# A change to a kernel

A Trainium2 kernel in raw Bass. Each change is traced through the code before it is run; then its result is given, and at the end why.

## The inputs

From the reference program:

~~~python
D_MODEL = 2048
BATCH = 1
SEQ = 512
DEPTH = 1
HEAD_DIM = 128
HEADS_PER_GROUP = 4
DILATED_GROUPS = ((128, 1), (512, 4), (2048, 16))
N_ATTN_HEADS = HEADS_PER_GROUP * len(DILATED_GROUPS)
ATTN_WIDTH = N_ATTN_HEADS * HEAD_DIM
ATTN_OUT_WIDTH = HEADS_PER_GROUP * HEAD_DIM
ATTN_BLOCK = 128
ROPE_THETA = 10000.0
CONV_CHANNELS = D_MODEL // 2
CONV_WIDTH = 31
N_BRANCHES = 2
IN_SPLITS = [ATTN_WIDTH, 2 * ATTN_WIDTH, 3 * ATTN_WIDTH, 3 * ATTN_WIDTH + 2 * CONV_CHANNELS]
IN_COLS = 3 * ATTN_WIDTH + 2 * CONV_CHANNELS + N_BRANCHES * D_MODEL
PEER_HEADS = 8
PEER_N_KEYS = 128
PEER_N_EXPERTS = PEER_N_KEYS * PEER_N_KEYS
PEER_QUERY_DIM = 256
PEER_HALF = PEER_QUERY_DIM // 2
PEER_TOPK = 16
PEER_CHUNK = 128
NORM_EPS = 1e-6
MASK_VALUE = -1e30
kernel_name = 'hybrid_dilated_conformer_peer_block'
_drawn_inputs = setup_inputs
def setup_inputs(seed: int = 0) -> dict:
    key = jax.random.key(seed)
    ks = jax.random.split(key, 20)
    f32 = jnp.float32
    D = D_MODEL
    nrm = lambda k, shape, scale: jax.random.normal(k, shape, f32) * scale
    return {
        'x': nrm(ks[0], (BATCH, SEQ, D), 1.0),
        'c': nrm(ks[1], (BATCH, D), 1.0),
        'positions': (jnp.arange(SEQ, dtype=jnp.int32)[None, :]
                      + jax.random.randint(ks[2], (BATCH, 1), 0, 4096, dtype=jnp.int32)),
        'ada_w': nrm(ks[3], (DEPTH, D, 6 * D), 0.5 * D ** -0.5),
        'ada_b': nrm(ks[4], (DEPTH, 6 * D), 0.01),
        'norm_gains': 1.0 + nrm(ks[5], (DEPTH, 4, D), 0.05),
        'w_in': nrm(ks[6], (DEPTH, D, IN_COLS), D ** -0.5),
        'w_attn_o': nrm(ks[7], (DEPTH, ATTN_OUT_WIDTH, D), ATTN_OUT_WIDTH ** -0.5),
        'conv_w': nrm(ks[8], (DEPTH, CONV_WIDTH, 1, CONV_CHANNELS), CONV_WIDTH ** -0.5),
        'conv_b': nrm(ks[9], (DEPTH, CONV_CHANNELS), 0.01),
        'conv_ln_g': 1.0 + nrm(ks[10], (DEPTH, CONV_CHANNELS), 0.05),
        'conv_ln_b': nrm(ks[11], (DEPTH, CONV_CHANNELS), 0.01),
        'w_conv_o': nrm(ks[12], (DEPTH, CONV_CHANNELS, D), CONV_CHANNELS ** -0.5),
        'w_out': nrm(ks[13], (DEPTH, D, D), D ** -0.5),
        'peer_w_q': nrm(ks[14], (DEPTH, D, PEER_HEADS * PEER_QUERY_DIM), D ** -0.5),
        'peer_sub_keys': nrm(ks[15], (DEPTH, PEER_HEADS, 2, PEER_N_KEYS, PEER_HALF), PEER_HALF ** -0.5),
        'peer_down': nrm(ks[16], (DEPTH, PEER_N_EXPERTS, D), D ** -0.5),
        'peer_up': nrm(ks[17], (DEPTH, PEER_N_EXPERTS, D), (PEER_HEADS * PEER_TOPK) ** -0.5),
    }
def setup_inputs(seed=0):
    import zlib
    import numpy as np
    out = dict(_drawn_inputs(seed))
    spreads = {}
    factors = {'conv_ln_b': 3.607}
    for name, (base, spread) in spreads.items():
        noise = np.random.default_rng([zlib.crc32(name.encode()), seed]).standard_normal(out[name].shape)
        drawn = base * np.exp(spread * noise) if base else spread * noise
        out[name] = __import__('jax').numpy.asarray(drawn.astype(out[name].dtype))
    for name, factor in factors.items():
        out[name] = (out[name] * factor).astype(out[name].dtype)
    return out
~~~

## The kernel

This version passes the check below. Parts that the changes do not touch are left out, as marked.

~~~python
import concourse.bass as bass
from concourse import mybir
from contextlib import ExitStack
import itertools
D = 2048
S = 512
P = 128
DH = 128
HG = 4
NG = 3
DILATIONS = (1, 4, 16)
AW = NG * HG * DH
# ... lines 13 to 15 left out
PH = 8
TK = 16
# ... lines 18 to 21 left out
SCALE = float(DH) ** -0.5
# ... lines 23 to 34 left out
GROUPS = TT * 4
BLOCKS = GROUPS * 32
LAG = 24
UP_LAG = 22
WIDE = 168
END = BLOCKS + 64
ROUTE, STRIDE = 36, 23
# ... lines 42 to 48 left out
C_M0 = C_IOTA + TK
# ... lines 50 to 73 left out
            done[c, kind, i], act[c, kind, i], dve[c, kind, i] = d, a, v
            d += 4
            if kind in ("ao", "co", "x"):
                v += 4
            else:
                a += 4
    return done, act, dve
DONE, ATOOK, VTOOK = tail_counts()
def chunk_ends():
    out, plain = [], 0
    for c in range(len(TAIL)):
        for kind, i, k in tail_groups(c):
            for _ in range(k - 1):
                plain += 1
                out.append((False, plain))
            if k:
                out.append((True, DONE[c, kind, i] + 4))
    return out
ENDS = chunk_ends()
def tail_chunks(c):
    return sum(k for _, _, k in tail_groups(c))
TAIL_END = DONE[1, "sc2", 3] + 4
def block_pace():
    work = [k * (12 if kind in ("ga", "gc", "co", "out") else 6 if kind == "ao" else 9 if kind == "x" else 4) / max(k, 1)
            for kind, _, k in tail_groups(1) for _ in range(k)][:-28]
    out = [round(128 * at / sum(work)) for at in itertools.accumulate(work)]
    out += 4 * [128] + [129, 130, 131, 132, 133, 135, 136, 138]
    return out + [138 + 3 * (i + 1) // 2 for i in range(16)]
PACE = block_pace()
def slot_table(count, change, few, more):
    table, fills, last = [], {}, {}
    for b in range(count):
        s = b % few if b < change else (b - change) % more
        table.append((s, fills.get(s, 0), last.get(s)))
# ... lines 108 to 113 stand in the diff
T_KB = (0, 8, 16, 24, 96)
T_SLOT = slot_table(tail_chunks(0) + tail_chunks(1), tail_chunks(0), len(T_KB), 3)
def low_counts():
    on_dve = {(2, 2), (2, 3), (3, 0), (3, 1)}
    for g in range(NG):
        on_dve |= {(5 + 3 * g, 2), (5 + 3 * g, 3), (6 + 3 * g, 0), (6 + 3 * g, 1), (6 + 3 * g, 2)}
    count, n = {}, [0, 0]
    for chunk in itertools.product(range(13), range(4)):
        n[chunk in on_dve] += 1
        count[chunk] = n[chunk in on_dve]
    return on_dve, count
LOW_ON_DVE, LOW_COUNT = low_counts()
EARLY = (3, 4, 7, 10)
class Steps:
    def __init__(self, eng, sem):
        self.eng, self.sem, self.n = eng, sem, 0
    def did(self, ins):
        ins.then_inc(self.sem, 1)
        self.n += 1
        return self.n
    def seen(self, value):
        self.eng.wait_ge(self.sem, value)
    def link(self, ins):
        self.seen(self.did(ins))
def block_kernel(nc, x, ada_w, ada_rows, w_in, w_attn_o, w_conv_o, w_out, w_q, down, up, keysT, pos, small, const, out):
    fp32 = mybir.dt.float32
    fp32r = mybir.dt.float32r
    i32 = mybir.dt.int32
    u32 = mybir.dt.uint32
    ALU = mybir.AluOpType
    ACT = mybir.ActivationFunctionType
    AX = mybir.AxisListType.X
    ctx = ExitStack()
    with ctx:
        def sem(name):
            return ctx.enter_context(nc.semaphore(name))
# ... lines 150 to 156 left out
        def view(kb, *dims):
            size = 1
            for d in dims:
                size *= d
            where, start = (front, int(kb * KB)) if kb < FRONT else (back, int(kb * KB) - FRONT * KB)
            a = where[:, start:start + size]
            if len(dims) == 2:
                return a.rearrange("p (a b) -> p a b", a=dims[0])
            if len(dims) == 3:
                return a.rearrange("p (a b c) -> p a b c", a=dims[0], b=dims[1])
            return a
# ... lines 168 to 220 left out
        same = cst[:, C_SEL:C_SEL + P]
# ... lines 222 to 226 left out
        iota = cst[:, C_IOTA:C_IOTA + TK]
        sc_w = sml[:, S_CW:S_CW + CO * CW].rearrange("p (c j) -> p c j", c=CO)
        gain = sml[:, S_GAIN:S_GAIN + 4 * KT].rearrange("p (g k) -> p g k", g=4)
        adab = sml[:, S_ADAB:S_ADAB + 6 * KT].rearrange("p (g k) -> p g k", g=6)
        tring = [view(kb, 4, NT) for kb in T_KB]
        x_row = [view(kb, D) for kb in T_KB]
        hT = view(32, KT, S)
        mixT = view(112, KT, S)
        ada_ring = [view(64 + 8 * s, D) for s in range(4)]
        acc = [view(169 + 8 * s, D) for s in range(2)]
        sgc = view(185, HG, S)
        sqt = view(185, HG, S - P)
        keys = [view(104, KT, P), view(169, KT, P)]
        sc = [view(kb, KT, P) for kb in (169, 144, 152, 160)]
        row = view(191, S - P)
        h2r = view(177, D)
        diag = view(24, 32, 32)
        g3r = view(28, NT)
        zs = view(30, NT)
        d_row = [view(kb, D) for kb in D_KB]
        u_row = [view(kb, D) for kb in U_KB]
        M = 193 + C_M0 / KB
        hot = view(M, 4 * TK, TK)
        idx4 = view(M + 4, 2, P).bitcast(u32)
        cand = view(202.5, 2, TK * TK)
        gate4 = view(204.5, 2, P)
        gate = view(205.5, PH, TK)
# ... lines 254 to 259 stand in the diff
        top = view(207.5, 2, TK)
        topi = view(207.625, 2, TK).bitcast(u32)
        den = view(202.4, 2)
        rden = view(202.42, 2)
        zq = view(202.44, 4)
        pre = view(202.1, 2, TK)
        gel = view(202.225, 2, TK)
        actv = view(201.5, 2, TK)
        scr_o = nc.dram_tensor("attn_parts", [NG, S, OW], fp32, kind="Internal").ap()
        consts_in = sem("consts_in")
        pos_in = sem("pos_in")
        x_in = [sem(f"x_in{t}") for t in range(TT)]
        ada_in = [sem(f"ada_in{s}") for s in range(4)]
        ada_used = sem("ada_used")
        ada_summed = sem("ada_summed")
        shift_copied = sem("shift_copied")
        ada2_in = [sem(f"ada2_in{s}") for s in range(4)]
        ada2_used = sem("ada2_used")
        early_in = [sem(f"early_in{s}") for s in range(4)]
        early_used = sem("early_used")
        early_done = sem("early_done")
        early_read = sem("early_read")
        w_in_sem = [sem(f"w_in{s}") for s in range(4)]
        w_used = sem("w_used")
        w_high_done, w_low_done, w_low_dve = sem("w_high_done"), sem("w_low_done"), sem("w_low_dve")
        h_high = sem("h_high")
        csil_ready = sem("csil_ready")
# ... lines 287 to 314 left out
        attnT_done = sem("attnT_done")
        attnT_ready = sem("attnT_ready")
        conv_ready = sem("conv_ready")
        lnsum_done = sem("lnsum_done")
        ln_centred = sem("ln_centred")
        ln_sq = sem("ln_sq")
        lnsq_done = sem("lnsq_done")
        ln_var = sem("ln_var")
        ln_std_ready = sem("ln_std_ready")
        ln_norm = sem("ln_norm")
        convT_ready = sem("convT_ready")
        h_joined = sem("h_joined")
        t_in = [sem(f"t_in{s}") for s in range(len(T_KB))]
        t_used = sem("t_used")
        g_done = sem("g_done")
        act_took = sem("act_took")
        dve_took = sem("dve_took")
        mix_ready = sem("mix_ready")
        adaT_done = sem("adaT_done")
        modc_ready = sem("modc_ready")
        sqs_used = sem("sqs_used")
        sq2_ready = sem("sq2_ready")
        ss_done = sem("ss_done")
        std2_ready = sem("std2_ready")
        h2n_ready = sem("h2n_ready")
        h2_ready = sem("h2_ready")
        keys_in = sem("keys_in")
# ... lines 342 to 347 stand in the diff
        g3_done = sem("g3_done")
        g3_ready = sem("g3_ready")
        h2r_done = sem("h2r_done")
        h2r_ready = sem("h2r_ready")
        dots_done = sem("dots_done")
        gelu_ready = sem("gelu_ready")
        act_ready = sem("act_ready")
        diag_ready = sem("diag_ready")
        u_used = sem("u_used")
        zsq_ready = sem("zsq_ready")
        zss_done = sem("zss_done")
        zstd_ready = sem("zstd_ready")
        x2r_done = sem("x2r_done")
        z_read = sem("z_read")
# ... lines 362 to 367 stand in the diff
            def ada_load(q):
                for i in range(4):
                    for j in range(2):
                        n = 8 * q + 2 * i + j
                        if n >= 4:
                            sp.wait_ge((ada_used, ada_summed)[j], n // 2 - 1)
                        c0 = (1 - j) * D + q * NT
                        nc.sync.dma_start(first_ada[n % 4], ada_w[c0 // NT, i]).then_inc(ada_in[n % 4], 16)
            def chunk(s, c0):
                nc.sync.dma_start(ring[s], w_in[c0 // NT, s]).then_inc(w_in_sem[s], 16)
            def early_load(G, half):
                phase = EARLY.index(G)
                j, q = phase // 2, 2 * (phase % 2) + half
                for i in range(4):
                    n = 8 * phase + 4 * half + i
                    if n >= 4:
                        sp.wait_ge(early_used, n - 3)
                    nc.sync.dma_start(early_ada[phase][i], ada_w[4 * (2 + j) + q, i]).then_inc(early_in[i], 16)
            def w_load(c0, G):
                for s in range(4):
                    if G - 1 in EARLY and s == 0:
                        if G - 1 == EARLY[1]:
                            sp.wait_ge(glu_ready, 8)
                        if G - 1 > EARLY[1]:
                            heads = HG * ((G - 5) // 3)
                            sp.wait_ge(pv_done, heads)
                            sp.wait_ge(z_ready, heads)
                        early_load(G - 1, 0)
                    if s < 3:
                        sp.wait_ge(w_used, 3 * (G - 1) + s + 1)
                    else:
                        sp.wait_ge(proj_done, 4 * G)
                    chunk(s, c0)
                    if G - 1 in EARLY and s == 0:
                        early_load(G - 1, 1)
            for q in range(4):
                ada_load(q)
                chunk(q, GLU0 + CC)
            w_load(GLU0, 1)
            w_load(GLU0 + CC + NT, 2)
            w_load(GLU0 + NT, 3)
            for g in range(NG):
                for part in range(3):
                    w_load(g * NT + part * AW, 4 + 3 * g + part)
            at = 0
            def put(dst, src):
                nonlocal at
                s, _, prev = T_SLOT[at]
                if prev is not None:
                    whole, value = ENDS[prev]
                    sp.wait_ge(g_done if whole else t_used, value)
                nc.sync.dma_start(dst[s], src).then_inc(t_in[s], 16)
                at += 1
            def rows(w, group, s):
                put([r[:, 0:w.shape[3], :] for r in tring], w[group, s])
            def stores(J):
                sp.wait_ge(out_ready, J + 1)
                r0 = 32 * J
                for c in range(4):
                    nc.sync.dma_start(out[r0:r0 + 32, c * NT:(c + 1) * NT], zs[32 * c:32 * c + 32, :]).then_inc(out_stored, 16)
            stored = 0
            def behind(c):
                nonlocal stored
                if c == 1:
                    i = at - tail_chunks(0) - 7
                    while i >= 0 and 32 * stored + 62 <= PACE[i]:
                        stores(stored)
                        stored += 1
            sp.wait_ge(proj_done, 52)
            nc.sync.dma_start(keys[0].rearrange("p k c -> p (k c)"), keysT).then_inc(keys_in, 16)
            for c, (t0, n) in enumerate(TAIL):
                for cg in range(4):
                    for s in range(4):
                        rows(w_in, GATE0 // NT + cg, s)
                        behind(c)
                    for s in range(4):
                        rows(w_in, GATE0 // NT + 4 + cg, s)
                        behind(c)
                    for s in range(2):
                        rows(w_attn_o, cg, s)
# ... lines 448 to 451 left out
                if c == 1:
                    sp.wait_ge(routed, 4)
# ... lines 454 to 467 left out
                stores(J)
            sp.wait_ge(out_stored, 64 * GROUPS)
        @block.gpsimd
        def _(pool):
            def low(G, s):
                pool.wait_ge(w_high_done, 4 * G + s + 1)
                nc.gpsimd.tensor_tensor(wl[s], ring[s], wh[s % 2].bitcast(fp32), ALU.subtract).then_inc(w_low_done, 1)
            for s in range(4):
                low(0, s)
                for k in range(4 * s, 4 * s + 4):
                    pool.wait_ge(h_high, k + 1)
                    nc.gpsimd.tensor_tensor(x_low[:, k, :], h_tmp[k % 2], x_high[:, k, :].bitcast(fp32),
                                            ALU.subtract).then_inc(hT_ready, 1)
            for G in range(1, 13):
                for s in range(4):
                    if (G, s) not in LOW_ON_DVE:
                        low(G, s)
            pool.wait_ge(h_joined, 4)
            for n in range(2 * KT):
                if n >= 4:
                    pool.wait_ge(ada2_used, n - 3)
                j, i = 2 + n // KT, n % KT
                nc.gpsimd.dma_start(ada_ring[n % 4], ada_rows[i * P:(i + 1) * P, (j - 2) * D:(j - 1) * D]).then_inc(ada2_in[n % 4], 16)
            def gather(table, row_, b, into):
                t, c = b // 128, b % 128
                nc.gpsimd.indirect_dma_start(
# ... lines 494 to 503 stand in the diff
                        pool.wait_ge(dots_done, prev + 1)
                    if i == WIDE:
                        pool.wait_ge(g_done, TAIL_END)
                    gather(down, d_row[s], i, d_in[s])
                b = i - UP_LAG
                if b >= 0:
                    s, _, prev = U_SLOT[b]
                    if prev is not None:
                        pool.wait_ge(u_used, prev + 1)
                    if b == WIDE:
                        pool.wait_ge(g_done, TAIL_END)
                    gather(up, u_row[s], b, u_in[s])
        @block.tensor
        def _(pe):
            def mm(o, a, b, start, stop):
                return nc.tensor.matmul(o, a, b, start=start, stop=stop)
            pe.wait_ge(consts_in, 32)
            def transpose_x(k):
                if k >= 3:
                    pe.wait_ge(h_high, k - 2)
                for t in range(TT):
                    ins = nc.tensor.transpose(ps[:, k % 3, t * P:(t + 1) * P], xt[:, t, k * P:(k + 1) * P], ident)
                ins.then_inc(xT_done, 1)
            def columns(bank, at, sums, count):
                for k in range(count):
                    ins = mm(ps[:, bank, at + k:at + k + 1], sums[:, k * P:(k + 1) * P], ones[:, 0:1], True, True)
                return ins
            def product(o, a_high, a_low, b_high, b_low, start, stop):
                mm(o, a_high, b_high, start, False)
                mm(o, a_high, b_low, False, False)
                return mm(o, a_low, b_high, False, stop)
            def split_ready(G, s):
                pe.wait_ge(w_low_dve if (G, s) in LOW_ON_DVE else w_low_done, LOW_COUNT[G, s])
            def project_chunk(G, half, s):
                split_ready(G, s)
                for m in range(4):
                    cols = slice(m * P, (m + 1) * P)
                    for k in range(4):
                        ins = product(ps[:, 4 * half + m, :], wh[s % 2][:, k, cols], wl[s][:, k, cols],
                                      x_high[:, 4 * s + k, :], x_low[:, 4 * s + k, :],
                                      s == 0 and k == 0, s == 3 and k == 3)
# ... lines 545 to 576 left out
            def shift_rows(q, i):
# ... lines 578 to 581 left out
                for kk in range(4):
                    ins = mm(ps[32 * kk:32 * kk + 32, 3, :], csil[:, 4 * i + kk:4 * i + kk + 1].to_broadcast([P, 32]),
# ... lines 584 to 612 left out
            for g, dil in enumerate(DILATIONS):
# ... lines 614 to 651 left out
                def values(h):
# ... lines 653 to 665 left out
                for h in range(HG):
                    turn(h)
                    values(h)
# ... lines 669 to 696 left out
            def g3_rows():
                pe.wait_ge(modc_ready, 3)
                for kb in range(4):
                    for c in range(4):
                        ins = mm(ps[32 * c:32 * c + 32, 7, kb * P:(kb + 1) * P],
                                 modc[:, 3, 4 * c + kb:4 * c + kb + 1].to_broadcast([P, 32]), ident, True, True)
# ... lines 703 to 715 left out
            def weighted_rows(b):
                s, fills, _ = U_SLOT[b]
# ... lines 718 to 725 left out
                ins.then_inc(u_used, 1)
# ... lines 727 to 738 left out
            def retrieve(upto):
                nonlocal pos_
                while pos_ < upto:
                    b = pos_
                    if b % 32 == 0 and b < BLOCKS:
                        for i in range(4):
                            h2_quarter(b // 32, i)
                    if 0 <= b - LAG < BLOCKS:
                        weighted_rows(b - LAG)
# ... lines 748 to 754 left out
            def chunk_in():
                s, fills, _ = T_SLOT[chunk_at]
                pe.wait_ge(t_in[s], 16 * (fills + 1))
                return s
            def chunk_out(c):
                nonlocal chunk_at
                chunk_at += 1
                if c == 1:
                    retrieve(PACE[chunk_at - 1 - tail_chunks(0)])
            def tail(c):
                t0, n = TAIL[c]
                tok = slice(t0, t0 + n)
                def group(chunks, per, src, place, free, base, between=None, tok=tok, behind=None):
                    n = tok.stop - tok.start
                    for s in range(chunks):
                        r = tring[chunk_in()]
                        for m in range(4):
# ... lines 772 to 776 left out
                            if s == chunks - 1:
                                ins.then_inc(g_done, 1)
                        if s < chunks - 1:
                            ins.then_inc(t_used, 1)
# ... lines 781 to 787 left out
                def squares(buf, count, first, last):
                    for i in range(count):
                        ins = mm(ps[:, 6, 0:n], ones, buf[:, i, 0:n], first and i == 0, last and i == count - 1)
                    return ins
                for cg in range(4):
                    if cg:
                        group(4, 4, hT, plain, dve_took, VTOOK[c, "co", cg - 1])
                    elif c == 0:
# ... lines 796 to 827 left out
                for t in range(t0 // P, (t0 + n) // P):
                    r = x_row[chunk_in()]
                    for m in range(4):
# ... lines 831 to 834 left out
                        ins.then_inc(g_done, 1)
# ... lines 836 to 842 left out
                for go, q0, qn in QUERIES[c]:
                    for i in range(4):
                        def scores():
                            for m in range(4):
# ... lines 847 to 849 left out
                                ins.then_inc(g_done, 1)
# ... lines 851 to 853 left out
                        elif go:
# ... lines 855 to 864 left out
        def _(act):
# ... lines 866 to 869 left out
            nc.scalar.dma_start(cosT.bitcast(i32), pos[0:1, :].to_broadcast([P, S])).then_inc(pos_in, 16)
# ... lines 871 to 913 left out
            for g in range(NG):
                W0 = 0 if g == 0 else P
                more = g < NG - 1
                if more:
# ... lines 918 to 923 left out
                if more:
# ... lines 925 to 952 left out
                if more:
# ... lines 954 to 978 left out
            def gate_exp(t, n):
                act.wait_ge(gap2_ready, 4 * t + n + 1)
                g_ = gate[:, 2 * n:2 * n + 2, :]
                A(g_, g_, ACT.Exp).then_inc(exp2_ready, 1)
# ... lines 983 to 991 left out
            def block_weights(b):
# ... lines 993 to 995 left out
                if b >= 32:
                    act.wait_ge(u_used, b - 31)
                A(diag[:, b % 32, :], same[:, 0:32], ACT.Copy, scale=actv[:, n % 2, b % 16:b % 16 + 1]).then_inc(diag_ready, 1)
            def z_squares(J):
                act.wait_ge(u_used, 32 * (J + 1))
# ... lines 1001 to 1007 left out
            def retrieve(upto):
                nonlocal pos_
                while pos_ < upto:
                    b = pos_
                    if b % 32 == 0 and b < BLOCKS:
                        h2_quarters(b // 32)
                    unit = b // 16 - 1
                    if 0 <= 16 * unit < BLOCKS:
# ... lines 1016 to 1025 left out
                    t, at = b // 128 + 1, b % 128 - ROUTE - 16
                    if 2 <= t < TT and at >= 0 and at % STRIDE == 0 and at < 4 * STRIDE:
                        gate_exp(t, at // STRIDE)
                    pos_ += 1
            chunk_at = 0
            def passed(c, chunks):
                nonlocal chunk_at
                chunk_at += chunks
                if c == 1:
                    retrieve(PACE[chunk_at - 1 - tail_chunks(0)])
            def tail(c):
                t0, n = TAIL[c]
                tok = slice(t0, t0 + n)
                for cg in range(4):
# ... lines 1040 to 1042 left out
                    for m in range(4):
                        act.wait_ge(g_done, DONE[c, "ga", cg] + m + 1)
# ... lines 1045 to 1048 left out
                    for m in range(4):
                        act.wait_ge(g_done, DONE[c, "gc", cg] + m + 1)
                        if c or cg:
                            act.wait_ge(mix_ready, 16 * c + 4 * cg)
                        elif m == 0:
# ... lines 1054 to 1059 left out
                for i in range(4):
                    passed(c, 3)
                    for m in range(4):
                        act.wait_ge(g_done, DONE[c, "out", i] + m + 1)
# ... lines 1064 to 1083 left out
                for go, q0, qn in QUERIES[c]:
                    for i in range(4):
                        passed(c, 3)
                        for m in range(4):
                            act.wait_ge(g_done, DONE[c, "q" + go, i] + m + 1)
                            if m == 0 and i:
                                act.wait_ge(g_done, DONE[c, "sc" + go, i - 1] + 4)
                            elif m == 0 and go:
                                act.wait_ge(g_done, DONE[c, "sc", 3] + 4)
                            A(sqt[:, m, 0:qn], ps[:, m, 0:qn], ACT.Copy).then_inc(act_took, 1)
                        for m in range(4):
                            act.wait_ge(g_done, DONE[c, "sc" + go, i] + m + 1)
# ... lines 1096 to 1110 left out
        def _(dve):
# ... lines 1112 to 1117 left out
            st.link(V.tensor_scalar(rt2, rt1, 1.0 / TWO_PI, ROUND, ALU.mult, ALU.add))
            st.link(V.tensor_scalar(rt2, rt2, ROUND, None, ALU.subtract))
            for c in (PI_C1, PI_C2, PI_C3):
                st.link(V.scalar_tensor_tensor(rt1, rt2, -c, rt1, ALU.mult, ALU.add))
            st.link(V.tensor_scalar(rt2, rt1, TWO_PI / 4, None, ALU.add))
            st.link(V.tensor_scalar(cosT, rt2, TWO_PI / 2, -TWO_PI, ALU.is_gt, ALU.mult))
            st.link(V.tensor_tensor(rt2, rt2, cosT, ALU.add))
# ... lines 1125 to 1132 left out
            for q in range(4):
                for i in range(4):
                    n = 8 * q + 2 * i
                    dve.wait_ge(ada_in[n % 4], 16 * (n // 4 + 1))
                    for kk in range(4):
                        total, part = first_sum[0], first_ada[n % 4][:, kk, :]
                        weight = csil[:, 4 * i + kk:4 * i + kk + 1]
                        if i == 0 and kk == 0:
                            ins = V.tensor_scalar(total, part, weight, None, ALU.mult)
                        else:
# ... lines 1143 to 1146 left out
                            ins = V.scalar_tensor_tensor(total, part, weight, total, ALU.mult, ALU.add)
# ... lines 1148 to 1157 left out
                st.link(V.tensor_tensor(colA[:, ks], ps[:, 3, 0:4], adab[:, 1, ks], ALU.add))
                st.link(V.scalar_tensor_tensor(colA[:, ks], colA[:, ks], 1.0, gain[:, 0, ks], ALU.add, ALU.mult))
                V.tensor_tensor(colB[:, ks], ps[:, 3, 4:8], adab[:, 0, ks], ALU.add).then_inc(ab_ready, 1)
# ... lines 1161 to 1166 left out
            def conv_pair(c0, lows, early=None):
# ... lines 1168 to 1170 left out
                for j in range(1, CW):
                    for c in (c0, c0 + 1):
                        total, tap, src = conv_sum[c - c0], sc_w[:, c, j:j + 1], u[:, c, j:j + S]
                        if j == 1:
                            last[c] = st.did(V.tensor_scalar(total, src, tap, sml[:, S_CB + c:S_CB + c + 1], ALU.mult, ALU.add))
                        else:
                            st.seen(last[c])
                            last[c] = st.did(V.scalar_tensor_tensor(total, src, tap, total, ALU.mult, ALU.add))
# ... lines 1179 to 1182 left out
                for c in (c0, c0 + 1):
                    st.seen(last[c])
                    V.scalar_tensor_tensor(cv[:, c, :], cv[:, c, :], sc_w[:, c, 0:1], conv_sum[c - c0],
                                           ALU.mult, ALU.add).then_inc(conv_ready, 1)
            def early_condition(G):
                phase = EARLY.index(G)
                for half in range(2):
# ... lines 1190 to 1193 left out
                    for i in range(4):
                        n = 8 * phase + 4 * half + i
                        dve.wait_ge(early_in[i], 16 * (n // 4 + 1))
                        for k in range(4):
                            part, weight = early_ada[phase][i][:, k, :], csil[:, 4 * i + k:4 * i + k + 1]
                            total = early_sum[half]
                            if i == 0 and k == 0:
                                ins = V.tensor_scalar(total, part, weight, None, ALU.mult)
                            else:
# ... lines 1203 to 1206 left out
                                ins = V.scalar_tensor_tensor(total, part, weight, total, ALU.mult, ALU.add)
# ... lines 1208 to 1211 left out
            def early_modulation(G, bank):
# ... lines 1213 to 1215 left out
                V.tensor_tensor(modc[:, j, ks], ps[:, bank, 0:8], adab[:, 2 + j, ks], ALU.add).then_inc(early_read, 1)
# ... lines 1217 to 1226 left out
            def rope(dst, g, h, bank, n):
# ... lines 1228 to 1234 left out
                if dil == 1:
                    ins = V.tensor_tensor(o, rt1, rt2, ALU.add)
                else:
                    ins = V.tensor_tensor(o.rearrange("p (r l) -> p l r", r=TT), rt1.rearrange("p (l r) -> p l r", r=TT),
                                          rt2.rearrange("p (l r) -> p l r", r=TT), ALU.add)
# ... lines 1240 to 1242 left out
            for g in range(NG):
                W0 = 0 if g == 0 else P
                early_condition(4 + 3 * g)
                for part, dst in ((0, q_sb), (1, k_sb)):
                    for h in range(HG):
                        n = 8 * g + 4 * part + h
                        if n:
                            dve.wait_ge(rope_ready, n)
                        rope(dst, g, h, 4 * (1 - part) + h, 16 + 12 * g + 4 * part + h + 1)
                    if part == 0:
                        conv_pair(2 * g + 2, {2: (5 + 3 * g, 2), 9: (5 + 3 * g, 3), 15: (6 + 3 * g, 0), 22: (6 + 3 * g, 1),
                                                29: (6 + 3 * g, 2)}, 4 + 3 * g)
                for h in range(HG):
# ... lines 1256 to 1260 left out
                    m_ = mask0 if g == 0 else mask1[g].unsqueeze(1).to_broadcast([P, TT, P])
                    part = sm[h % 2][:, :, W0:]
                    V.scalar_tensor_tensor(part, S_[:, :, W0:], SCALE, m_, ALU.mult, ALU.add).then_inc(s_read, 1)
# ... lines 1264 to 1267 left out
                    st.link(V.tensor_reduce(mx, part, AX, ALU.max))
                    V.tensor_tensor(part, part, mx.unsqueeze(2).to_broadcast([P, TT, 2 * P - W0]), ALU.subtract).then_inc(centred, 1)
                    dve.wait_ge(p_ready, H + 1)
                    V.tensor_reduce(o_sb[:, :, HG * DH + HG + h], part, AX, ALU.add).then_inc(z_ready, 1)
            dve.wait_ge(proj_done, 52)
            tokens0 = slice(0, P)
            V.tensor_tensor(hT[:, :, tokens0], x_high[:, :, tokens0].bitcast(fp32), x_low[:, :, tokens0].bitcast(fp32),
                            ALU.add).then_inc(h_joined, 1)
            dve.wait_ge(lnsum_done, 1)
            for c in range(CO):
                V.scalar_tensor_tensor(cv[:, c, :], ps[:, 7, :], -1.0 / CC, cv[:, c, :], ALU.mult, ALU.add).then_inc(ln_centred, 1)
            for t in range(1, TT):
                tokens_t = slice(t * P, (t + 1) * P)
                V.tensor_tensor(hT[:, :, tokens_t], x_high[:, :, tokens_t].bitcast(fp32), x_low[:, :, tokens_t].bitcast(fp32),
                                ALU.add).then_inc(h_joined, 1)
# ... lines 1283 to 1291 left out
            st.link(V.tensor_tensor(stat_d, zz_[:, :, 0, :], zz_[:, :, 1, :], ALU.add))
            st.link(V.tensor_tensor(stat_d, stat_d, zz_[:, :, 2, :], ALU.add))
# ... lines 1294 to 1298 left out
            V.tensor_scalar(ln_std, ps[:, 7, :], 1.0 / CC, EPS, ALU.mult, ALU.add).then_inc(ln_var, 1)
# ... lines 1300 to 1303 left out
            def combine(t):
                dve.wait_ge(og_in[t], 16)
                for g in range(NG):
                    for h in range(HG):
                        part = og[t][:, g, h * DH:(h + 1) * DH]
                        dst = og[t][:, 0, h * DH:(h + 1) * DH]
                        cf = coef[:, t, g, h:h + 1]
                        if g == 0:
                            ins = V.tensor_scalar(dst, part, cf, None, ALU.mult)
                        else:
                            dve.wait_ge(og_used, HG * (NG * t + g - 1) + h + 1)
                            ins = V.scalar_tensor_tensor(dst, part, cf, dst, ALU.mult, ALU.add)
                        ins.then_inc(og_used, 1)
            combine(0)
            def modulation(j):
                if j < 2:
                    dve.wait_ge(early_read, len(EARLY))
                else:
                    dve.wait_ge(adaT_done, j - 1)
                    ins = V.tensor_tensor(modc[:, j, :], ps[:, 7, KT * j:KT * (j + 1)], adab[:, 2 + j, :], ALU.add)
# ... lines 1324 to 1329 left out
                elif j == 2:
                    st.link(ins)
                    ins = V.scalar_tensor_tensor(modc[:, 2, :], modc[:, 2, :], 1.0, gain[:, 2, :], ALU.add, ALU.mult)
                ins.then_inc(modc_ready, 1)
            summed = 0
            def condition(count):
                nonlocal summed
                for n in range(summed, summed + count):
                    j, i = 2 + n // KT, n % KT
                    dve.wait_ge(ada2_in[n % 4], 16 * (n // 4 + 1))
                    if i == 0:
                        ins = V.tensor_scalar(acc[j % 2], ada_ring[n % 4], csil[:, 0:1], None, ALU.mult)
                    else:
                        dve.wait_ge(ada2_used, n)
                        ins = V.scalar_tensor_tensor(acc[j % 2], ada_ring[n % 4], csil[:, i:i + 1], acc[j % 2], ALU.mult, ALU.add)
                    ins.then_inc(ada2_used, 1)
                summed += count
            def first8(vals, inds, src, count):
                for i in range(count):
                    st.did(V.max(vals[:, i, 0:8], src[:, i, :]))
                st.seen(st.n)
                for i in range(count):
                    st.did(V.max_index(inds[:, i, 0:8], vals[:, i, 0:8], src[:, i, :]))
                st.seen(st.n)
            def next8(vals, inds, src, count):
                for i in range(count):
                    st.did(V.match_replace(src[:, i, :], vals[:, i, 0:8], src[:, i, :], LOWEST))
                st.seen(st.n)
                for i in range(count):
                    st.did(V.max(vals[:, i, 8:16], src[:, i, :]))
                st.seen(st.n)
# ... lines 1361 to 1369 stand in the diff
                        dve.wait_ge(u_used, 128 * (t - 1))
                        dve.wait_ge(act_took, ATOOK[1, "sc2", 3] + 4)
                    first8(v12, i12, sc[t][:, 4 * n:4 * n + 4, :], HG)
                elif step == 1:
                    next8(v12, i12, sc[t][:, 4 * n:4 * n + 4, :], HG)
                elif step == 2:
                    st.did(V.tensor_copy(i12f, i12))
                    for hh in range(2):
                        a_ = v12[:, 2 * hh, :].unsqueeze(2).to_broadcast([P, TK, TK])
                        b_ = v12[:, 2 * hh + 1, :].unsqueeze(1).to_broadcast([P, TK, TK])
                        st.did(V.tensor_tensor(cand[:, hh, :].rearrange("p (a b) -> p a b", a=TK), a_, b_, ALU.add))
                    st.seen(st.n)
                    first8(top, topi, cand, 2)
                elif step == 3:
                    next8(top, topi, cand, 2)
                    V.tensor_tensor(gate[:, 2 * n:2 * n + 2, :], top, top[:, :, 0:1].to_broadcast([P, 2, TK]),
                                    ALU.subtract).then_inc(gap2_ready, 1)
                    st.did(V.tensor_scalar(pair[:, :, 0, :], topi, 4, None, ALU.logical_shift_right))
                    st.link(V.tensor_scalar(pair[:, :, 1, :], topi, TK - 1, None, ALU.bitwise_and))
                    st.link(V.tensor_copy(pairf, pair.rearrange("p h b s -> p (h b s)")))
                elif step == 4:
                    st.link(V.tensor_tensor(hot, pairf.unsqueeze(2).to_broadcast([P, 4 * TK, TK]),
                                            iota.unsqueeze(1).to_broadcast([P, 4 * TK, TK]), ALU.is_equal))
# ... lines 1393 to 1410 stand in the diff
                        ins = V.tensor_tensor(in_blocks(gate4, t, j, s, n), rows[:, :, :, s],
                                              rden[32 * j:32 * j + 32].unsqueeze(2).to_broadcast([32, 2, 4]), ALU.mult)
                ins.then_inc(gate_ready, 1)
            def dot(b):
                s, fills, _ = D_SLOT[b]
                if b % 32 == 0:
                    dve.wait_ge(h2r_ready, 4 * (b // 32 + 1))
                dve.wait_ge(d_in[s], 16 * (fills + 1))
                V.tensor_tensor_reduce(d_row[s], d_row[s], h2r, 1.0, 0.0, ALU.mult, ALU.add,
                                       pre[:, b // 16 % 2, b % 16:b % 16 + 1]).then_inc(dots_done, 1)
            def unit_act(n):
                dve.wait_ge(gelu_ready, n + 1)
                dve.wait_ge(gate_ready, 4 * (n // 8) + 2 + 2 * (n % 2))
                if n >= 2:
                    dve.wait_ge(diag_ready, 16 * (n - 1))
                at = 16 * (n % 8)
                V.tensor_tensor(actv[:, n % 2, :], gel[:, n % 2, :], gate4[:, n // 8 % 2, at:at + 16], ALU.mult).then_inc(act_ready, 1)
            def finish(J):
                dve.wait_ge(zstd_ready, J + 1)
                if J:
                    dve.wait_ge(out_stored, 64 * J)
                else:
                    dve.wait_ge(g3_ready, 1)
                st.link(V.reciprocal(zq[:, 2:3], zq[:, 1:2]))
                V.scalar_tensor_tensor(zs, ps[:, 4 + J % 2, :], zq[:, 2:3], g3r, ALU.mult, ALU.mult).then_inc(z_read, 1)
                dve.wait_ge(z_read, J + 1)
                dve.wait_ge(x2r_done, J + 1)
                V.tensor_tensor(zs, zs, ps[:, 7, :], ALU.add).then_inc(out_ready, 1)
            pos_ = 0
            def retrieve(upto):
                nonlocal pos_
                while pos_ < upto:
# ... lines 1443 to 1446 left out
                    if b < BLOCKS:
                        dot(b)
                    unit = b // 16 - 1
                    if b % 16 == 5 and 0 <= 16 * unit < BLOCKS:
                        unit_act(unit)
                    if b == 3:
                        gates(0, 3)
                    t, at = b // 128 + 1, b % 128 - ROUTE
                    if 2 <= t < TT and 0 <= at < 4 * STRIDE:
                        n, step = at // STRIDE, at % STRIDE
                        if step % 2 == 0 and step < 12:
                            route(t, n, step // 2)
                        if step == 20:
                            gates(t, n)
                    pos_ += 1
            chunk_at = 0
            def passed(c, chunks):
                nonlocal chunk_at
                chunk_at += chunks
                if c == 1:
                    retrieve(PACE[chunk_at - 1 - tail_chunks(0)])
            def tail(c):
# ... lines 1469 to 1471 left out
                for cg in range(4):
# ... lines 1473 to 1475 left out
                    for m in range(4):
                        dve.wait_ge(act_took, ATOOK[c, "ga", cg] + m + 1)
                        dve.wait_ge(g_done, DONE[c, "ao", cg] + m + 1)
# ... lines 1479 to 1484 left out
                    elif c == 0:
                        condition(1)
                    for m in range(4):
                        dve.wait_ge(act_took, ATOOK[c, "gc", cg] + m + 1)
                        dve.wait_ge(g_done, DONE[c, "co", cg] + m + 1)
                        V.tensor_tensor(sgc[:, m, 0:n], sgc[:, m, 0:n], ps[:, m, 0:n], ALU.mult).then_inc(dve_took, 1)
                    for m in range(4):
                        dve.wait_ge(dve_took, VTOOK[c, "co", cg] + m + 1)
                        mixed = mixT[:, mix_at(4 * cg + m), tok]
                        V.tensor_tensor(mixed, mixed, sgc[:, m, 0:n], ALU.add).then_inc(mix_ready, 1)
# ... lines 1495 to 1507 left out
                for i in range(4):
                    y_ = hT[:, 4 * i:4 * i + 4, tok]
                    st.did(V.tensor_tensor(y_, y_, row[:, 0:n].unsqueeze(1).to_broadcast(wide), ALU.mult))
                st.seen(st.n)
                for t in range(n // P):
                    tokens_t = slice(t0 + t * P, t0 + (t + 1) * P)
                    for m in range(4):
                        dve.wait_ge(g_done, DONE[c, "x", t] + m + 1)
                        for k in range(4):
                            ins = V.scalar_tensor_tensor(mixT[:, 4 * m + k, tokens_t], hT[:, 4 * m + k, tokens_t],
                                                         modc[:, 0, 4 * m + k:4 * m + k + 1], ps[:, m, k * P:(k + 1) * P],
                                                         ALU.mult, ALU.add)
# ... lines 1520 to 1524 left out
                for i in range(4):
                    V.tensor_tensor(hT[:, 4 * i:4 * i + 4, tok], mixT[:, 4 * i:4 * i + 4, tok],
                                    row[:, 0:n].unsqueeze(1).to_broadcast(wide), ALU.mult).then_inc(h2n_ready, 1)
                for i in range(4):
# ... lines 1529 to 1534 left out
                    if i:
                        gates(c, i - 1)
                if c:
                    gates(c, 3)
# ... lines 1539 to 1544 left out
def constants():
# ... lines 1546 to 1563 left out
    c[:, C_IOTA:C_IOTA + TK] = np.arange(TK)
# ... lines 1565 to 1580 left out
    ins = {
        "x": np.asarray(x)[0], "ada_w": blocks(np.asarray(ada_w)[0, :, 0:4 * D]), "ada_rows": np.asarray(ada_w)[0, :, 4 * D:],
        "w_in": blocks(np.asarray(w_in)[0]), "w_attn_o": blocks(np.asarray(w_attn_o)[0], 2),
        "w_conv_o": blocks(np.asarray(w_conv_o)[0]), "w_out": blocks(np.asarray(w_out)[0]),
        "w_q": blocks(np.asarray(peer_w_q)[0]), "down": np.asarray(peer_down)[0], "up": np.asarray(peer_up)[0],
        "keysT": keysT, "pos": np.asarray(positions), "small": small, "const": constants(),
# ... lines 1587 to 1596 left out
~~~

## The check

Each version is built for the chip and then run in the instruction-level simulator with its race detector on. The run must end, and the outputs must be finite and agree with the reference within bounds. A version can fail by a data race, a semaphore race, a deadlock, NaN or inf, wrong values, a read of memory that it has not written, or a refusal by the build. The simulator fills memory that was never written with NaN and refuses most reads of bytes that still belong to an earlier tile.

## Change 1, to the kernel above

~~~diff
--- before.py
+++ after.py
@@ -108,6 +108,10 @@
         fills[s] = fills.get(s, 0) + 1
         last[s] = b
     return table
+LAYOUT = ({0: (("experts", 0),), 8: (("gates", 3),),
+           3: (("experts", 1), ("gates", 0), ("experts", 2), ("gates", 1), ("experts", 3), ("gates", 2))},
+          {0: (("experts", 0),), 3: (("experts", 1),), 6: (("experts", 2), ("gates", 0)),
+           9: (("experts", 3), ("gates", 1)), 16: (("gates", 2), ("gates", 3))})
 D_KB, U_KB = (64, 72, 80, 0, 8), (88, 96, 104, 16, 169)
 D_SLOT = slot_table(BLOCKS, WIDE, 3, len(D_KB))
 U_SLOT = slot_table(BLOCKS, WIDE, 3, len(U_KB))
@@ -254,6 +258,7 @@
         v12 = view(206, HG, TK)
         i12 = view(206.25, HG, TK).bitcast(u32)
         i12f = view(206.5, HG, TK)
+        number = [view(200.75, 2, TK), view(201, 2, TK)]
         picked = view(206.75, 2, 2, TK)
         pair = view(207, 2, 2, TK).bitcast(u32)
         pairf = view(207.25, 2 * 2 * TK)
@@ -342,6 +347,8 @@
         gap2_ready = sem("gap2_ready")
         exp2_ready = sem("exp2_ready")
         routed = sem("routed")
+        numbered = sem("numbered")
+        weighed = sem("weighed")
         gate_ready = sem("gate_ready")
         d_in = [sem(f"d_in{s}") for s in range(len(D_KB))]
         u_in = [sem(f"u_in{s}") for s in range(len(U_KB))]
@@ -362,6 +369,9 @@
         out_ready = sem("out_ready")
         out_stored = sem("out_stored")
         dve_step, act_step = sem("dve_step"), sem("act_step")
+        def in_blocks(buf, t, j, s, n):
+            at = 32 * j + 8 * n
+            return buf[32 * s:32 * s + 32, t % 2, at:at + 8].rearrange("p (h q) -> p h q", h=2)
         block = ctx.enter_context(nc.Block())
         @block.sync
         def _(sp):
@@ -494,10 +504,24 @@
                     out=row_, out_offset=None, in_=table[:, :],
                     in_offset=bass.IndirectOffsetOnAxis(ap=idx4[:, t % 2, c:c + 1], axis=0),
                 ).then_inc(into, 16)
+            def lay_out(buf, values, t, n):
+                for j in range(4):
+                    for s in range(4):
+                        part = values[32 * j:32 * j + 32].rearrange("p h (q s) -> p h q s", s=4)
+                        ins = nc.gpsimd.tensor_copy(in_blocks(buf, t, j, s, n), part[:, :, :, s])
+                return ins
             pool.wait_ge(ada2_used, 2 * KT)
             for i in range(BLOCKS + UP_LAG):
                 if i < BLOCKS:
                     s, _, prev = D_SLOT[i]
+                    t = i // 128
+                    for what, n in LAYOUT[t].get(i % 128, ()) if t < 2 else ():
+                        if what == "experts":
+                            pool.wait_ge(numbered, 4 * t + n + 1)
+                            lay_out(idx4, number[n % 2], t, n).then_inc(routed, 1)
+                        else:
+                            pool.wait_ge(weighed, 4 * t + n + 1)
+                            lay_out(gate4, gate[:, 2 * n:2 * n + 2, :], t, n).then_inc(gate_ready, 1)
                     if i % 128 < 32 and i % 8 == 0:
                         pool.wait_ge(routed, 4 * (i // 128) + i % 128 // 8 + 1)
                     if prev is not None:
@@ -1361,9 +1385,6 @@
                 for i in range(count):
                     st.did(V.max_index(inds[:, i, 8:16], vals[:, i, 8:16], src[:, i, :]))
                 st.seen(st.n)
-            def in_blocks(buf, t, j, s, n):
-                at = 32 * j + 8 * n
-                return buf[32 * s:32 * s + 32, t % 2, at:at + 8].rearrange("p (h q) -> p h q", h=2)
             def route(t, n, step):
                 if step == 0:
                     if n == 0 and t >= 2:
@@ -1393,18 +1414,27 @@
                     hot4 = hot.rearrange("p (m s) a -> p m s a", m=HG)
                     st.link(V.tensor_tensor(hot4, hot4, i12f.unsqueeze(2).to_broadcast([P, HG, TK, TK]), ALU.mult))
                     st.link(V.tensor_reduce(picked.rearrange("p h b s -> p (h b s)"), hot, AX, ALU.add))
+                elif t < 2:
+                    if 4 * t + n >= 2:
+                        dve.wait_ge(routed, 4 * t + n - 1)
+                    ins = V.scalar_tensor_tensor(number[n % 2], picked[:, :, 0, :], float(P), picked[:, :, 1, :], ALU.mult, ALU.add)
+                    ins.then_inc(numbered, 1)
                 else:
                     for j in range(4):
                         for s in range(4):
                             rows = picked[32 * j:32 * j + 32].rearrange("p h b (q s) -> p h b q s", s=4)
                             ins = V.scalar_tensor_tensor(in_blocks(idx4, t, j, s, n), rows[:, :, 0, :, s], float(P),
                                                          rows[:, :, 1, :, s], ALU.mult, ALU.add)
-                    ins.then_inc(routed, 1)
+                    if t >= 2:
+                        ins.then_inc(routed, 1)
             def gates(t, n):
                 dve.wait_ge(exp2_ready, 4 * t + n + 1)
                 g_ = gate[:, 2 * n:2 * n + 2, :]
                 st.link(V.tensor_reduce(den, g_, AX, ALU.add))
                 st.link(V.reciprocal(rden, den))
+                if t < 2:
+                    V.tensor_tensor(g_, g_, rden.unsqueeze(2).to_broadcast([P, 2, TK]), ALU.mult).then_inc(weighed, 1)
+                    return
                 for j in range(4):
                     for s in range(4):
                         rows = g_[32 * j:32 * j + 32].rearrange("p h (q s) -> p h q s", s=4)
~~~

### Trace

1. Hunks in order.
 - `LAYOUT`: per block tile t = 0, 1, the trip at which the Pool queue lays out an experts or gates pair n.
 - `number`: two `[P, 2, TK]` fp32 buffers, 128 bytes each, at 200.75 and 201 KiB.
 - Semaphores `numbered` and `weighed`.
 - `in_blocks` moves from the vector block to kernel scope.
 - Pool: `lay_out` (16 `tensor_copy`) into `idx4` or `gate4`, incrementing `routed` or `gate_ready`.
 - Vector `route` step 5, t < 2: one op into `number[n % 2]`, preceded by a `routed` wait from the third call on. For t ≥ 2 the old loop stays.
 - Vector `gates`, t < 2: normalises `gate` in place, increments `weighed`, returns.

2. Shapes and legality. `values[32*j:32*j+32]` is [32, 2, 16]; split with s=4 and indexed at s it is [32, 2, 4]. `in_blocks` takes 8 columns as [32, 2, 4]. These match. All operands are SBUF, so the rule that GpSimd cannot touch PSUM is not in play. Starts are at 32j and 32s, and dim 0 steps one row. Experts go from fp32 to the u32 `idx4`; 16383 is exact in fp32, and the removed vector op converted the same way. The Trainium skill lists `tensor_copy` among GpSimd's operations and does not say that the starts must agree.

3. Space. `number` occupies 200.75–200.875 and 201–201.125. Printed neighbours: `actv` from 201.5, `pre` from 202.1. `idx4` ends at M + 5, and M depends on `C_M0`, and so on `C_IOTA`, whose line is left out, so that side cannot be formed. `hot` and `idx4` lie below it in the same stretch.

4. Semaphore values for t=0. Pool trip 0 waits `numbered` ≥ 1, lays out, `routed` = 1; then the gather's wait `routed` ≥ 1 covers the Q7 cross-core hazard between copies and the index read. Trips 1 and 2 gather with `prev` None. Trip 3 takes experts 1 (`numbered` 2), gates 0 (`weighed` 1), experts 2 (3), gates 1 (2), experts 3 (4), gates 2 (3). The dict writes key 8 before 3, but lookup is by i, so gates 3 (`weighed` 4) comes at trip 8. On the vector side route(0,2) waits `routed` ≥ 1 and route(0,3) waits ≥ 2. Each needed layout asks only for an earlier `numbered`, or for gates(0,0) and so on, called by `if i: gates(c, i - 1)`. No cycle arises.

5. Could gates 3 hang at trip 8? `gates(0, 3)` runs after `dot(3)`, and gather 3 is issued on trip 3. The first reader, `unit_act(0)`, runs at b = 21 and asks `gate_ready` ≥ 2; `unit_act(1)` at 37 asks 4. This closes.

6. Could the Pool fail to reach trip 0 during the first tail? It passes `ada2_used` ≥ 32, fed by `condition`. The printed call is under `elif c == 0`; other calls are left out. Dots start with the second tail's first chunk and already need those gathers, but the new wait in route(0,2) needs the Pool to reach trip 0 within the first tail's queries. Nothing printed places a `condition` call after them.

7. t=1 pacing. The last 28 entries of `PACE` are 128 four times, then 129, 130, 131, 132, 133, 135, 136, 138, then sixteen more. With four chunks per query group, i=1 holds 128, i=2 holds 129–132, i=3 holds 133, 135, 136, 138.

8. Trip 128 waits `numbered` 5, from route(1,0) at pace 128: no dot of block 128 is needed. Trip 131 waits 6, from route(1,1), also at pace 128. Route(1,2) waits `routed` 5, given on trip 128. Route(1,3) waits `routed` 6, given on trip 131; getting there, trip 130's up gather b = 108 has `prev` 105 and needs `u_used` 106. PE issues block 105 at position 129, during i=2. Progress holds.

9. Trip 134 waits `numbered` 7, from route(1,2). At most 132 dots precede it, needing gathers up to 131, already past. `weighed` 5 comes from gates(1,0) in i=1.

10. Trip 137 waits `numbered` 8 before gathering block 137. Does the vector queue want `dot(137)` before route(1,3)? After three chunks of i=3 it has retrieved to 136, last dot 135, and the Pool has issued gathers to 136: fine. After all four it would want dot 137, and a cycle would close. The vector lines at 1529–1534 that decide this are left out. The scalar queue, printed, uses `passed(c, 3)` ahead of the same group's results. No printed line shows the fourth chunk first.

11. Trip 144 waits `weighed` 8, from `if c: gates(c, 3)`, after the query loop at pace 138; gathers up to 143 are not blocked by it. `unit_act(8)` at b = 149 needs `gate_ready` 6, and `unit_act(9)` at 165 needs 8. Both are reachable.

12. Is `gate` overwritten while the Pool reads it? Route(1,n) step 3 writes it after position 37, where `unit_act(1)` waited `gate_ready` 4. Route(2,0) step 3 runs at 128+36+6 = 170, after `unit_act(9)` waited for 8. Both write-after-read questions are closed by those waits.

13. `number[n % 2]` reuse: route(t,n) waits `routed` ≥ 4t+n−1, which counts the layout of the pair two earlier. Example: t=1, n=0 waits 3, counting pair (0,2), which used slot 0. Closed.

14. Two engines increment `routed`: Pool 1–8, vector from 9. Vector's first is at b = 174; its dot waited for gather 174, issued behind trip 152's wait `routed` ≥ 8. `gate_ready` from the vector queue starts at 184, after its wait for 8. `idx4[0]` is rewritten after `u_used` ≥ 128. Ordered.

15. Only the last of 16 copies increments. The Trainium skill's GPSIMD page says that completion needs all eight cores, and each core takes its instructions in order, so the last copy's signal trails the other fifteen.

16. Weighing: no printed line yields a fault. The riskiest new access is the Pool's read of `gate` against the next `route`, closed by `dve.wait_ge(gate_ready, 4 * (n // 8) + 2 + 2 * (n % 2))`. The residual risk is a hang at trip 137, followed by an overlap below 200.75 KiB. The forecast is a pass.

Verdict before the run: it passes the check (chance of passing: 71 in 100).

### Result

The version failed with a data race.

~~~text
RaceCondition: Serialization hazard (Pool instruction with Q7 core 2 reading SBUF partitions 32-47 then Pool instruction with Q7 core 0 reading SBUF partitions 32-47): the earlier instruction completes at semaphore $203 >= 16 and engine Pool has only waited for $203 >= 0 when the current instruction issues; two Q7 cores both reading, or both writing, the same 16 SBUF partitions at the same time can corrupt data and hang the Pool engine (seen on trn2 hardware). Make the Pool engine wait for the earlier instruction's completion before it issues the current one.
Earlier instruction:
I-903 :  PL DMACopy out=[dt.float32@front_set+16384:[[28672, 128], [1, 2048]]] in=[dt.float32@in_down_set:[[2048, 16384], [1, 2048]], dt.uint32@back_set+22163:[[24528, 128], [1, 1]], R[Pool_last_index_901]] queue=qPoolDynamic mode=Copy oob_is_err=True cce_op=AluOpType.bypass single_packet=False ant_dge_precooked=False  update:S[d_in0]+=16
Current instruction:
I-915 :  PL TensorCopy out=[dt.uint32@back_set+22203:[[24528, 32], [1, 8]]] in=[dt.float32@back_set+807680:[[24528, 32], [4, 8]]] 
~~~

## Trying a fix

The earlier instruction, I-903, writes 64 KiB and increments d_in0: the gather of block 0. It reads `idx4` over 128 partitions, so core 2 reads 32-47. I-915 writes 40 columns past that gather's column, 32j + 8n with j = 1, n = 1: experts pair 1 on trip 3. Its input starts at partition 32, so core 0 reads 32-47. `lay_out`, called with no wait on `d_in`, set this off. Step 4 looked only at copies before a gather. The reverse slip follows: gates copies run before gather 3, 134 or 144 with no `gate_ready` wait, and experts before gather 131. Pool must wait for every issued gather, down and up, before a layout, and for the layout before going on. That keeps the copies on Pool.

~~~diff
--- before.py
+++ after.py
@@ -517,10 +517,15 @@
                     t = i // 128
                     for what, n in LAYOUT[t].get(i % 128, ()) if t < 2 else ():
+                        for table, into, upto in ((D_SLOT, d_in, i), (U_SLOT, u_in, i - UP_LAG)):
+                            for slot, fills, _ in table[max(0, upto - 3):max(0, upto)]:
+                                pool.wait_ge(into[slot], 16 * (fills + 1))
                         if what == "experts":
                             pool.wait_ge(numbered, 4 * t + n + 1)
                             lay_out(idx4, number[n % 2], t, n).then_inc(routed, 1)
+                            pool.wait_ge(routed, 4 * t + n + 1)
                         else:
                             pool.wait_ge(weighed, 4 * t + n + 1)
                             lay_out(gate4, gate[:, 2 * n:2 * n + 2, :], t, n).then_inc(gate_ready, 1)
+                            pool.wait_ge(gate_ready, 4 * t + n + 1)
                     if i % 128 < 32 and i % 8 == 0:
                         pool.wait_ge(routed, 4 * (i // 128) + i % 128 // 8 + 1)
~~~

All layouts fall on trips up to 144, below `WIDE`, so three slots serve each table and the last three entries cover every gather issued. Each new wait asks only for DMAs already issued or for the copies just queued, so it adds no cycle. Later increments of these semaphores follow the waits. What remains is what the first fault could hide: the hang at trip 137, if the left-out vector lines want dot 137 before route(1,3), or a space overlap of `number`. A pass is more likely. Chance of passing: 70 in 100.

The patched version deadlocked.

~~~text
DeadlockException: Deadlock detected!
simulate(): machine quiescent with 54 timeline(s) still parked — deadlock:
  core 0 I-12649: parked on DeviceAcquire { device: Engine { engine: PE, component: WAIT_STAGE }, role: OTHER, parts: DeviceParts { mask: 65535, mode: 0 } }
  core 0 I-12649: parked on SemWait { wait: SyncWait { sync_type: semaphore, id: 209, ant_name: Some("u_in1"), wait_mode: sem_ge_imm, wait_value: Some(624), wait_reg: None }, receive_overhead_ns: 29 }
  core 0 I-12650: parked on DeviceAcquire { device: Engine { engine: PE, component: WAIT_STAGE }, role: OTHER, parts: DeviceParts { mask: 65535, mode: 0 } }
  core 0 I-12651: parked on DeviceAcquire { device: Engine { engine: PE, component: WAIT_STAGE }, role: OTHER, parts: DeviceParts { mask: 65535, mode: 0 } }
[cut]
~~~

### A second try, on top of the first

The first fault is gone: Pool passed trip 3, and a deadlock that it hid now shows. The message, cut after four lines, has PE parked on u_in1 >= 624 = 16 x 39, slot 1 with fills 38: block 115. Pool issues that up gather on trip 137, after key 9 of `LAYOUT[1]`, which waits `numbered` >= 8 from route(1,3). PE takes block 115 at position 139, reached in the second sc2 chunk, where PACE is 141. Likely, by left-out lines, route(1,3) needs dot 137 or scores that PE issues later; either closes the cycle. Step 10 feared this trip. Experts 3 must come later, yet by trip 152, whose wait asks `routed` 8. Trip 144 fits; gates 1 can follow there, before `unit_act(8)` at position 149.

~~~diff
--- before.py
+++ after.py
@@ -112,5 +112,5 @@
            3: (("experts", 1), ("gates", 0), ("experts", 2), ("gates", 1), ("experts", 3), ("gates", 2))},
           {0: (("experts", 0),), 3: (("experts", 1),), 6: (("experts", 2), ("gates", 0)),
-           9: (("experts", 3), ("gates", 1)), 16: (("gates", 2), ("gates", 3))})
+           16: (("experts", 3), ("gates", 1), ("gates", 2), ("gates", 3))})
 D_KB, U_KB = (64, 72, 80, 0, 8), (88, 96, 104, 16, 169)
 D_SLOT = slot_table(BLOCKS, WIDE, 3, len(D_KB))
~~~

Trip 143 already waits for dot 140, which the vector queue reaches only past pace 138, after its query loop and `gates(c, 3)`. On trip 144 `numbered` 8 and `weighed` 6 to 8 therefore depend on no later gather, and PE has up gathers through block 121. Counts stay in order, and trip 152 and `unit_act(8)` still come later. `gate` is next rewritten at position 170. Left-out vector lines and a hidden space overlap remain as risks; a pass is likely. Chance of passing: 84 in 100.

The patched version passed the check.

The run confirms both repairs together; it was not made on a chip. The patch cures the fault and keeps the copies on Pool, giving up overlap between gathers and layouts; some waits, such as those between two layouts of one trip, are more than needed. "I-903, writes 64 KiB" is false: 64 KiB is where its rows start. The "second sc2 chunk" should be the second chunk of the q2 group, since `passed(c, 3)` stands ahead of that group's `q` results. How route(1,3) closes the cycle stayed a guess at left-out lines, and moving gates 1 was not tested alone. That Pool stood at the wait for `numbered` 8 is inferred too, since the message as printed shows no Pool line.

## Why change 1 failed

The first message states the rule that decides: two Q7 cores both reading, or both writing, the same 16 SBUF partitions need a wait on the earlier instruction's completion. In a Pool compute instruction the cores are counted from the operand's start partition, which is why the message gives partitions 32-47 to core 0. The passing kernel was protected because its Pool queue, which is printed whole, issues no compute instruction among its gathers: all of them come before the first, and their operands start at partition 0, as the index operand does. The hazard is real on trn2, so a chip is exposed.

The second fault goes by another rule: Pool issues in program order, so a wait ahead of a gather withholds it and all later ones. What the wait asks for must not need any of them. At trip 144 that holds: the gather of trip 143 already asks for a dot that comes, by the trace's reading of the query loop, after the last layout's values.

The trace in hindsight. Step 4 failed: for t = 0 its wait "covers the Q7 cross-core hazard between copies and the index read" only on trip 0, where the gather behind the copies asks for it; gather 3 has no such wait. The opposite order, copies behind a gather, was never tested, and between Q7 cores only write-then-read was treated as a hazard.

Step 2 noted starts "at 32j and 32s" but asked only about legality. Step 15 compared the copies with one another and not with the gathers; there its conclusion holds, since every copy spans 32 partitions and cores 0 and 1 serve the same halves.

The printed code showed the fault: `values[32 * j:32 * j + 32]` beside an index operand over all partitions, `LAYOUT` key 3, and no Pool wait on `d_in`. Step 16's "no printed line yields a fault" was therefore false, and the access that it called riskiest was not the one that failed.

Step 10 named the right trip for the second fault, but set it aside on the scalar queue's order, which does not settle the vector queue's or PE's. It asked only about dots, while the message shows PE waiting for an up gather of that trip. A hang at that trip did come, hidden at first behind the race. The overlap that step 16 feared did not show in the patched version. Of the steps that decide, 5, 8, 12 and 14 hold.

To carry over. When compute instructions move onto the Pool queue among indirect gathers, map each operand's partitions to Q7 cores from its start partition. Where two instructions give the same 16 partitions to different cores, even for two reads or two writes, look for a wait on the earlier one's completion. Then ask of each new wait in the queue whether what it waits for needs anything that stands behind it in that queue.
